# Re-ordering the prologue of the gated block: pinned SP loads, later row-scale of the first-half projections, and placement of the recurrent-gate weight split

A Trainium2 kernel in Tile, reviewed for correctness before it was run.

## The reference

~~~python
import math
import jax, jax.numpy as jnp
from jax import lax
import numpy as np
D_MODEL = 1024
BATCH = 1
SEQ = 512
DEPTH = 1
CHUNK = 64
LEFT_CHUNKS = 8
BAND = LEFT_CHUNKS + 1
N_HEADS = 16
HEAD_DIM = 64
D_ATTN = N_HEADS * HEAD_DIM
MAX_REL = 128
D_RNN = D_MODEL
N_RG_BLOCKS = 16
RG_BLOCK = D_RNN // N_RG_BLOCKS
CONV_W = 4
RG_C = 8.0
D_FF = ((8 * D_MODEL // 3 + 255) // 256) * 256
IN_COLS = 3 * D_ATTN + 2 * D_RNN + 2 * D_MODEL
EPS = 1e-6
NEG_INF = -1e30
kernel_name = "hybrid_chunked_attn_rglru_gated_block"
def rmsnorm(x, g):
    xf = x.astype(jnp.float32)
    var = jnp.mean(xf * xf, axis=-1, keepdims=True)
    return (xf * lax.rsqrt(var + EPS) * g.astype(jnp.float32)).astype(x.dtype)
def rel_bias_band(table):
    i = jnp.arange(CHUNK)[:, None]
    m = jnp.arange(BAND * CHUNK)[None, :]
    dist = i - m + LEFT_CHUNKS * CHUNK
    idx = jnp.clip(dist, -MAX_REL, MAX_REL) + MAX_REL
    return table[:, idx]
def chunked_band_attention(q, k, v, rel_table):
    B, S, _ = q.shape
    nc = S // CHUNK
    q = q.reshape(B, nc, CHUNK, N_HEADS, HEAD_DIM)
    k = k.reshape(B, nc, CHUNK, N_HEADS, HEAD_DIM)
    v = v.reshape(B, nc, CHUNK, N_HEADS, HEAD_DIM)
    pad = jnp.zeros((B, LEFT_CHUNKS, CHUNK, N_HEADS, HEAD_DIM), k.dtype)
    kp = jnp.concatenate([pad, k], axis=1)
    vp = jnp.concatenate([pad, v], axis=1)
    kb = jnp.concatenate([kp[:, j:j + nc] for j in range(BAND)], axis=2)
    vb = jnp.concatenate([vp[:, j:j + nc] for j in range(BAND)], axis=2)
    scale = 1.0 / math.sqrt(HEAD_DIM)
    s = jnp.einsum('bnqhd,bnkhd->bhnqk', q, kb).astype(jnp.float32) * scale
    s = s + rel_bias_band(rel_table).astype(jnp.float32)[None, :, None, :, :]
    key_chunk = jnp.arange(nc)[:, None] - LEFT_CHUNKS + (jnp.arange(BAND * CHUNK)[None, :] // CHUNK)
    valid = key_chunk >= 0
    s = jnp.where(valid[None, None, :, None, :], s, NEG_INF)
    p = jax.nn.softmax(s, axis=-1).astype(v.dtype)
    o = jnp.einsum('bhnqk,bnkhd->bnqhd', p, vb)
    return o.reshape(B, S, D_ATTN)
def causal_depthwise_conv(x, w, b):
    S = x.shape[1]
    xp = jnp.pad(x, ((0, 0), (CONV_W - 1, 0), (0, 0)))
    y = sum(xp[:, j:j + S] * w[j] for j in range(CONV_W))
    return y + b
def rg_lru(x, w_r, b_r, w_i, b_i, lam):
    B, S, D = x.shape
    xb = x.reshape(B, S, N_RG_BLOCKS, RG_BLOCK)
    r = jax.nn.sigmoid(jnp.einsum('bsnd,nde->bsne', xb, w_r).reshape(B, S, D) + b_r)
    i = jax.nn.sigmoid(jnp.einsum('bsnd,nde->bsne', xb, w_i).reshape(B, S, D) + b_i)
    log_a = -RG_C * r.astype(jnp.float32) * jax.nn.softplus(-lam.astype(jnp.float32))
    a = jnp.exp(log_a)
    mult = jnp.sqrt(-jnp.expm1(2.0 * log_a))
    bx = mult * (i * x).astype(jnp.float32)
    def combine(left, right):
        a1, b1 = left
        a2, b2 = right
        return a1 * a2, a2 * b1 + b2
    _, h = lax.associative_scan(combine, (a, bx), axis=1)
    return h.astype(x.dtype)
def setup_inputs(seed: int = 0) -> dict:
    key = jax.random.key(seed)
    ks = jax.random.split(key, 20)
    L = DEPTH
    def nrm(k, shape, fan_in):
        return jax.random.normal(k, shape, jnp.float32) * (fan_in ** -0.5)
    x = jax.random.normal(ks[0], (BATCH, SEQ, D_MODEL), jnp.float32)
    norm_mix_g = 1.0 + 0.05 * jax.random.normal(ks[1], (L, D_MODEL), jnp.float32)
    w_in = nrm(ks[2], (L, D_MODEL, IN_COLS), D_MODEL)
    b_merge = 0.01 * jax.random.normal(ks[3], (L, 2 * D_MODEL), jnp.float32)
    rel_table = 0.5 * jax.random.normal(ks[4], (L, N_HEADS, 2 * MAX_REL + 1), jnp.float32)
    w_attn_out = nrm(ks[5], (L, D_ATTN, D_MODEL), D_ATTN)
    conv_w = nrm(ks[6], (L, CONV_W, D_RNN), CONV_W)
    conv_b = 0.01 * jax.random.normal(ks[7], (L, D_RNN), jnp.float32)
    w_rg_r = nrm(ks[8], (L, N_RG_BLOCKS, RG_BLOCK, RG_BLOCK), RG_BLOCK)
    b_rg_r = 0.01 * jax.random.normal(ks[9], (L, D_RNN), jnp.float32)
    w_rg_i = nrm(ks[10], (L, N_RG_BLOCKS, RG_BLOCK, RG_BLOCK), RG_BLOCK)
    b_rg_i = 0.01 * jax.random.normal(ks[11], (L, D_RNN), jnp.float32)
    u = jax.random.uniform(ks[12], (L, D_RNN), jnp.float32, 0.9, 0.999)
    a0 = u ** (1.0 / RG_C)
    rg_lambda = jnp.log(a0) - jnp.log1p(-a0)
    w_rnn_out = nrm(ks[13], (L, D_RNN, D_MODEL), D_RNN)
    w_o = nrm(ks[14], (L, D_MODEL, D_MODEL), D_MODEL)
    norm_ffn_g = 1.0 + 0.05 * jax.random.normal(ks[15], (L, D_MODEL), jnp.float32)
    w_ffn_in = nrm(ks[16], (L, D_MODEL, 2 * D_FF), D_MODEL)
    w_ffn_out = nrm(ks[17], (L, D_FF, D_MODEL), D_FF)
    final_norm_g = 1.0 + 0.05 * jax.random.normal(ks[18], (D_MODEL,), jnp.float32)
    return {"x": x, "norm_mix_g": norm_mix_g, "w_in": w_in, "b_merge": b_merge,
            "rel_table": rel_table, "w_attn_out": w_attn_out, "conv_w": conv_w,
            "conv_b": conv_b, "w_rg_r": w_rg_r, "b_rg_r": b_rg_r, "w_rg_i": w_rg_i,
            "b_rg_i": b_rg_i, "rg_lambda": rg_lambda, "w_rnn_out": w_rnn_out, "w_o": w_o,
            "norm_ffn_g": norm_ffn_g, "w_ffn_in": w_ffn_in, "w_ffn_out": w_ffn_out,
            "final_norm_g": final_norm_g}
def reference(x, norm_mix_g, w_in, b_merge, rel_table, w_attn_out, conv_w, conv_b,
              w_rg_r, b_rg_r, w_rg_i, b_rg_i, rg_lambda, w_rnn_out, w_o,
              norm_ffn_g, w_ffn_in, w_ffn_out, final_norm_g):
    h = x
    splits = [D_ATTN, 2 * D_ATTN, 3 * D_ATTN, 3 * D_ATTN + D_RNN,
              3 * D_ATTN + 2 * D_RNN, 3 * D_ATTN + 2 * D_RNN + D_MODEL]
    for l in range(DEPTH):
        xn = rmsnorm(h, norm_mix_g[l])
        u = jnp.einsum('bsd,de->bse', xn, w_in[l])
        q, k, v, xr, gr, ga, gb = jnp.split(u, splits, axis=-1)
        ya = chunked_band_attention(q, k, v, rel_table[l]) @ w_attn_out[l]
        xc = causal_depthwise_conv(xr, conv_w[l], conv_b[l])
        hr = rg_lru(xc, w_rg_r[l], b_rg_r[l], w_rg_i[l], b_rg_i[l], rg_lambda[l])
        yb = (hr * jax.nn.gelu(gr)) @ w_rnn_out[l]
        gates = jax.nn.sigmoid(jnp.concatenate([ga, gb], axis=-1) + b_merge[l])
        g_a, g_b = jnp.split(gates, 2, axis=-1)
        h = h + (g_a * ya + g_b * yb) @ w_o[l]
        hn = rmsnorm(h, norm_ffn_g[l])
        gu = hn @ w_ffn_in[l]
        g, up = jnp.split(gu, 2, axis=-1)
        h = h + (jax.nn.silu(g) * up) @ w_ffn_out[l]
    return rmsnorm(h, final_norm_g)
_drawn_inputs = setup_inputs
def setup_inputs(seed=0):
    import zlib
    import numpy as np
    out = dict(_drawn_inputs(seed))
    spreads = {}
    factors = {'norm_mix_g': 2.9,
     'b_merge': 25.827,
     'conv_b': 3.199,
     'b_rg_r': 38.212,
     'b_rg_i': 34.542,
     'norm_ffn_g': 4.39}
    for name, (base, spread) in spreads.items():
        noise = np.random.default_rng([zlib.crc32(name.encode()), seed]).standard_normal(out[name].shape)
        drawn = base * np.exp(spread * noise) if base else spread * noise
        out[name] = __import__('jax').numpy.asarray(drawn.astype(out[name].dtype))
    for name, factor in factors.items():
        out[name] = (out[name] * factor).astype(out[name].dtype)
    return out
~~~

## The kernel before

This version passed the check below.

Parts that the change does not touch are left out, as marked.

~~~python
from contextlib import ExitStack
import concourse.bass as bass
import concourse.tile as tile
from concourse import mybir
from concourse._compat import with_exitstack
from concourse.masks import make_identity
F32 = mybir.dt.float32
F32R = mybir.dt.float32r
AF = mybir.ActivationFunctionType
ALU = mybir.AluOpType
PSUM = bass.MemoryType.PSUM
P = 128
D = 1024
S = 512
KT = D // P
NT = S // P
HEADS = 16
HD = 64
DFF = 2816
FT = DFF // P
MAXREL = 128
EPS = 1e-6
NEG = -1e30
GELU_C = 0.7978845608028654
GELU_A = 0.044715
C_Q, C_K, C_V, C_XR, C_GR, C_GA, C_GB = (i * D for i in range(7))
V_CW, V_CB, V_BR, V_BI, V_LAM, V_BM, V_GF = 0, 32, 40, 48, 56, 64, 80
NV = 88
CW = 256
N_PLAIN = 3
GROUP = 2
COPIES = [1] * 16
ADDS_AT = (9, 11, 13, 15)
ADDS = {"fg1": 1, "fg2": 1}
PAIR_TILES = 2 * (11 - N_PLAIN) - (4 - (N_PLAIN - 1))
@with_exitstack
def block_kernel(ctx: ExitStack, tc: tile.TileContext, x, norm_mix_g, w_in, b_merge, rel_table,
                 w_attn_out, conv_w, conv_b, w_rg_r, b_rg_r, w_rg_i, b_rg_i, rg_lambda,
                 w_rnn_out, w_o, norm_ffn_g, w_ffn_in, w_ffn_out, final_norm_g, out):
    nc = tc.nc
    pe, dve, act, pool, sp = nc.tensor, nc.vector, nc.scalar, nc.gpsimd, nc.sync
    def pool_of(name, bufs=1, side="left"):
        return tc.tile_pool(name=name, bufs=bufs, side=side, reuse_waits="tile")
# ... lines 44 to 47 left out
    top.tile([P, 120], F32, name="top_fill")
    cp = ctx.enter_context(pool_of("cp"))
    cp.tile([P, 8], F32, name="cp_fill")
# ... lines 51 to 58 left out
    ps = ctx.enter_context(tc.tile_pool(name="ps", bufs=2, space=PSUM))
    dr = ctx.enter_context(tc.tile_pool(name="dr", bufs=1, space=bass.MemoryType.DRAM))
    def f(ap):
        return ap.bitcast(F32)
    def mm_tile(name, tag="mm"):
        return ps.tile([P, S], F32, tag=tag, bufs=4 if tag == "mm" else 2, name=name)
    def mm3(o, sh, sl, mh, ml, start, stop, parts=False, tied=False):
        ins = pe.matmul(o, sh, mh, start=start, stop=False, skip_group_check=parts)
        if tied:
            tc.keep_in_program_order(ins)
        pe.matmul(o, sh, ml, start=False, stop=False, skip_group_check=parts)
        pe.matmul(o, sl, mh, start=False, stop=stop, skip_group_check=parts)
    def split(hi, lo, src):
        act.activation(hi, src, AF.Copy)
        dve.tensor_sub(lo, src, f(hi))
    def split_pair(o, src):
        split(o[:, 0], o[:, 1], src)
    def cols(src, col, width=CW):
        return (src, col, width)
    chunks = []
    index = {}
# ... lines 80 to 129 left out
    whole, every = slice(0, CW), slice(0, S)
    raws = {}
    extra = {}
    def load(name, k, pieces=1):
        _, parts, rows, kts = chunks[index[name]]
        wide = sum(width for *_, width in parts)
        n = min(4 * CW // wide, kts - k)
        at = rows + k * P
        raw = out_raw_home(name) if name[:2] == "fo" else wp.tile([P, n, wide], F32, tag="raw", bufs=3, name=f"raw_{name}_{k}")
        to = 0
        for src, col, width in parts:
            for a in range(0, n, n // pieces):
                b = a + n // pieces
                sp.dma_start(out=raw[:, a:b, to:to + width],
                             in_=src[at + a * P:at + b * P, col:col + width].rearrange("(k p) e -> p k e", p=P))
            to += width
        raws[name, k] = raw
    barrier = ["o_w11"]
    spare = [None]
# ... lines 149 to 151 left out
    def out_raw_home(name):
        n = raw_count[0] = raw_count[0] + (out_room[0] is not None)
        pl, bufs = (out_room[0], 2) if n % 5 in (2, 4) else (wp, 3)
        return pl.tile([P, 2, S], F32, tag="raw", bufs=bufs, name=f"raw_{name}")
    def out_home(name):
        n = out_count[0] = out_count[0] + 1
        pl, bufs = (wp, 4) if n % 7 in (1, 2, 3, 4) else (out_room[0], 3)
        return pl.tile([P, 2, 2, S], F32R, tag="whl", bufs=bufs, name=f"whl_{name}")
    lows = []
    def high_first(hi, lo, src):
        act.activation(hi, src, AF.Copy)
        lows.append(lambda: dve.tensor_sub(lo, src, f(hi)))
    def low_parts(n=0):
# ... lines 165 to 169 left out
    for g in groups:
        for kind in ("t1", "t2", "t3", "t4"):
            t = dr.tile([P, len(g), S], F32, name=f"out_{kind}_{g[0]}")
# ... lines 173 to 180 left out
    def out_copy(kind, g):
        tc.keep_in_program_order(sp.dma_start(out=out_t[kind, g[0]][0][:], in_=out_rows(g, *{"t1": (0, 1), "t2": (1, 1), "t3": (1, 1), "t4": (1, 0)}[kind])))
    def out_add(kind, g, after=None):
        if after is not None:
            cell = cp.tile([P, NT], F32, tag="lsum", bufs=2, name=f"cell_{kind}_{g[0]}")
            tc.keep_in_program_order(pool.tensor_copy(cell[:, 0:1], after))
        what = {"t1": lambda: out_rows(g, 0, 0), "t3": lambda: out_rows(g, 0, 1),
                "t2": lambda: out_t["t1", g[0]][0][:], "t4": lambda: out_t["t2", g[0]][0][:]}[kind]()
        tc.keep_in_program_order(pool.dma_start(out=out_t[kind, g[0]][0][:], in_=what, accum_op=ALU.add, max_dma_last_dim=4096))
    copies = [(out_copy, kind, g) for kinds in (("t1", "t3"), ("t2",), ("t4",)) for g in groups for kind in kinds]
    adds = [(out_add, kind, g) for kinds in (("t1", "t3"), ("t2",), ("t4",)) for g in groups for kind in kinds]
# ... lines 192 to 195 left out
    def out_sums(name, rows):
        kind, i = name.split("_")
        i = int(i)
        if kind == "t4":
            hl = spare[0].tile([P, 2, S], F32R, tag="act", bufs=13, name=f"whl_{name}")
        else:
            hl = out_home(name)
        if kind == "t4":
            if i not in t4_raw:
                raw = out_raw_home(name)
                for n, i_ in enumerate(paired[i - paired[0]:][:2]):
                    sp.dma_start(out=raw[:, n], in_=out_t_at("t4", i_))
                    t4_raw[i_] = raw[:, n]
            raw = t4_raw[i]
        else:
            raw = out_raw_home(name)
        if kind == "t12":
            sp.dma_start(out=raw[:, 0], in_=out_t_at("t1", i))
            sp.dma_start(out=raw[:, 1], in_=out_t_at("t2", i))
        elif kind == "t3b":
            sp.dma_start(out=raw[:, 0], in_=out_t_at("t3", i))
            sp.dma_start(out=raw[:, 1], in_=w_ffn_out[rows + P:rows + 2 * P, S:])
        else:
            low_parts()
            high_first(hl[:, 0], hl[:, 1], raw)
            return lambda part, k, at=every: hl[:, part, at]
        low_parts()
        high_first(hl[:, 0], hl[:, 1], raw[:])
        return lambda part, k, at=every: hl[:, part, k, at]
    v_t1, v_t2 = [], []
    def v_raw(kind, kh, half, u):
        raw = wp.tile([P, 2, S], F32, tag="raw", bufs=3, name=f"raw_v_{kind}_{kh}{half}{u}")
        at = kh * S + u * CW
        for n, gr in enumerate(v_groups[half]):
            sp.dma_start(out=raw[:, :, n * CW:(n + 1) * CW],
                         in_=w_in[at:at + CW, C_V + gr * CW:C_V + (gr + 1) * CW].rearrange("(k p) e -> p k e", p=P))
        return raw[:]
    def v_weight_sums(u):
        b11, b12, b22 = v_raw("t", 0, 0, u), v_raw("t", 0, 1, u), v_raw("t", 1, 1, u)
        t1, t2 = (aw.tile([P, 2, S], F32, tag="v", bufs=4, name=f"v_t{n}_{u}")[:] for n in (1, 2))
# ... lines 236 to 239 left out
    def v_weights(kind):
        hl = [wp.tile([P, 2, 2, S], F32R, tag="whl", bufs=4, name=f"whl_v_{kind}_{u}") for u in range(2)]
        for u in range(2):
# ... lines 243 to 246 left out
            elif kind == "t3":
                src = v_raw(kind, 0, 0, u)
                tc.keep_in_program_order(dve.tensor_sub(src, v_t2[u], src))
            else:
                src = v_raw(kind, int(kind[1]) - 1, int(kind[2]) - 1, u)
# ... lines 252 to 255 left out
    kept_sums = {(w, n): dr.tile([2, P, D], F32, name=f"{w}_t{n}") for w, n in (("o", 1), ("o", 2), ("f", 1), ("f", 2), ("f", 3))}
    kept_parts = {(w, n): dr.tile([2, P, 2 * D], F32, name=f"{w}_hl{n}") for w, n in (("o", 3), ("o", 4), ("f", 4))}
    def kept_block(dst, w, kh, half, u):
        at = kh * S + u * CW
        sp.dma_start(out=dst, in_={"o": w_o, "f": w_ffn_in}[w][at:at + CW, half * S:half * S + S].rearrange("(k p) e -> p k e", p=P))
    def sums_kept(pl, w, u):
        tiles = [pl.tile([P, 2, S], F32R, tag=f"b{n}", name=f"{w}_b{n}_{u}")[:] for n in range(4)]
        b11, b12, b21, b22 = (f(b) for b in tiles)
        for n, b in enumerate((b11, b12, b21, b22)):
            kept_block(b, w, n // 2, n % 2, u)
        tc.keep_in_program_order(dve.tensor_sub(b12, b12, b11))
        dve.tensor_sub(b22, b22, b12)
        dve.tensor_sub(b11, b22, b11)
        dve.tensor_sub(b21, b21, b22)
        for n, b in ((1, b12), (2, b22), (3, b11)):
            if (w, n) in kept_sums:
                sp.dma_start(out=kept_sums[w, n][u], in_=b.rearrange("p k e -> p (k e)"))
        for n, hi, lo in ((3, tiles[1], tiles[0]), (4, tiles[3], tiles[2])):
            if (w, n) not in kept_parts:
                continue
            act.activation(hi, f(lo), AF.Copy)
            dve.tensor_sub(lo, f(lo), f(hi))
            for part, o in enumerate((hi, lo)):
                sp.dma_start(out=kept_parts[w, n][u][:, part * D:(part + 1) * D], in_=f(o).rearrange("p k e -> p (k e)"))
    o_room = []
    def kept_weights(w, kind):
        if (w, kind) == ("f", "t4"):
            hl = [[sums_room.tile([P, 2, S], F32R, tag=f"t{1 + u}{part}", bufs=1, name=f"whl_f_t4_{u}{part}") for part in range(2)]
                  for u in range(2)]
            for u in range(2):
                for part in range(2):
                    ins = sp.dma_start(out=f(hl[u][part][:]).rearrange("p k e -> p (k e)"), in_=kept_parts[w, 4][u][:, part * D:(part + 1) * D])
                    if u == part == 0:
                        tc.keep_in_program_order(ins)
            return lambda part, k: hl[k // 2][part][:, k % 2]
        pl, bufs = (o_room[0], 2) if w == "o" and kind in ("w11", "t2", "t4") else (wp, 4)
        hl = [pl.tile([P, 2, 2, S], F32R, tag="whl", bufs=bufs, name=f"whl_{w}_{kind}_{u}") for u in range(2)]
        for u in range(2):
            if kind[0] == "t" and (w, int(kind[1])) in kept_parts:
                sp.dma_start(out=f(hl[u][:]).rearrange("p a k e -> p (a k e)"), in_=kept_parts[w, int(kind[1])][u])
                continue
            raw = wp.tile([P, 2, S], F32, tag="raw", bufs=3, name=f"raw_{w}_{kind}_{u}")
            if kind[0] == "w":
                kept_block(raw[:], w, int(kind[1]) - 1, int(kind[2]) - 1, u)
            else:
                sp.dma_start(out=raw[:].rearrange("p k e -> p (k e)"), in_=kept_sums[w, int(kind[1])][u])
# ... lines 302 to 308 left out
    def f_raw(unit, kind, kh, side, u):
# ... lines 310 to 312 left out
        raw = pl.tile([P, 2, S], F32, tag="raw", bufs=bufs, name=f"raw_{unit}_{kind}_{kh}{side}{u}")
# ... lines 314 to 317 left out
    def f_sum(unit, n, u, a, b):
        t = f_sums[n, u] = sums_room.tile([P, 2, S], F32, tag=f"t{n}{u}", bufs=1, name=f"t{n}_{unit}_{u}")[:, :, 0:f_side(unit)]
        return dve.tensor_sub(t, a, b)
    def f_weights(unit, kind):
        hl = [wp.tile([P, 2, 2, S], F32R, tag="whl", bufs=4, name=f"whl_{unit}_{kind}_{u}")[:, :, :, 0:f_side(unit)]
# ... lines 323 to 346 left out
    def prefetch(n):
        while len(made) < min(n, len(chunks), index.get(barrier[0], len(chunks))):
# ... lines 349 to 364 left out
            for k in range(0, kts, step):
                n_ = min(step, kts - k)
                if name in extra:
                    hl = extra[name].tile([P, 2, n_, wide], F32R, tag="whl", bufs=4, name=f"whl_{name}_{k}")
                elif name[:2] == "fo":
                    hl = out_home(name)
                else:
                    hl = wp.tile([P, 2, n_, wide], F32R, tag="whl", bufs=4, name=f"whl_{name}_{k}")
# ... lines 373 to 390 left out
    xt = [nm.tile([P, D], F32, name=f"x{t}") for t in range(NT)]
    for t in range(2):
        sp.dma_start(out=xt[t][:], in_=x[t * P:(t + 1) * P, :])
    idle = tg_.tile([P, S], mybir.dt.bfloat16, tag="tg", name="idle")
    dve.memset(idle[:], 0.0)
    busy = ps.tile([P, S], F32, tag="mm", bufs=4, name="busy")
    for _ in range(8):
        tc.keep_in_program_order(pe.matmul(busy[:], idle[:, 0:P], idle[:], start=True, stop=True))
    gm_r = nm.tile([8, P], F32, name="gm_r")
    act.dma_start(out=gm_r[:], in_=norm_mix_g.rearrange("(t p) -> t p", p=P))
    ident = cp.tile([P, P], F32, name="ident")
    make_identity(nc, ident[:])
    eps_t = cp.tile([P, 1], F32, name="eps_t")
    dve.memset(eps_t[:], EPS)
    warm = cp.tile([P, 1], F32, name="warm")
# ... lines 406 to 411 left out
    wrg_raw = nm.tile([P, 8, 2, 64], F32, name="wrg_raw")
    vr = nm.tile([NV, P], F32, name="vr")
# ... lines 414 to 420 left out
    tab = nm.tile([HEADS, 2 * MAXREL + 1], F32, name="tab")
    act.dma_start(out=tab[:], in_=rel_table)
    def rstd(ssq, name):
        sd = cp.tile([P, 1], F32, tag="sd", bufs=4, name=f"sd_{name}")
        act.activation(sd[:], ssq, AF.Sqrt, bias=eps_t[:], scale=1.0 / D)
        rs = cp.tile([P, 1], F32, tag="rs", bufs=4, name=f"rs_{name}")
        dve.reciprocal(rs[:], sd[:])
        return rs
    def norm_half(pl, src, ssq, g, dst, half, name, whole_of, then=None, between=None, order=(0, 2, 4, 6), banks=None):
        xs = []
        for i in range(2):
            t = 2 * half + i
            rs = rstd(ssq[t], f"{name}{t}")
            xsc = pl.tile([P, D], F32, tag="xs", bufs=2, name=f"xs_{name}{t}")
# ... lines 435 to 438 left out
        for jp in order:
            if between:
                between(jp)
            pts = (banks(jp) if banks else
                   [ps.tile([P, 256], F32, tag=tag, bufs=2, name=f"pt_{name}{half}_{jp + j}") for j, tag in enumerate("ts")])
# ... lines 444 to 459 left out
    def features(pl, tag, name):
        t = pl.tile([P, KT, 2, S], F32R, tag=tag, name=name)
        return t, [t[:, k] for k in range(KT)]
    gm = cp.tile([P, 8], F32, name="gm")
    xn_all, xnT = features(xnp, "xn", "xnT")
    vc = cp.tile([P, NV], F32, name="vc")
    hb = cp.tile([P, 32], F32, name="hb")
    gf = vc[:, V_GF:V_GF + 8]
    def vectors():
        vp = ps.tile([P, S], F32, tag="t", bufs=2, name="vp")
        tc.keep_in_program_order(pe.transpose(vp[:, 0:NV], vr[:], ident[0:NV, 0:NV]))
        dve.tensor_copy(vc[:], vp[:, 0:NV])
        pool.tensor_scalar(hb[:, 0:16], vc[:, V_BR:V_BR + 16], 0.5, None, ALU.mult)
        pool.tensor_scalar(hb[:, 16:32], vc[:, V_BM:V_BM + 16], 0.5, None, ALU.mult)
    def softplus_neg():
        lam = vc[:, V_LAM:V_LAM + 8]
        al = cp.tile([P, 8], F32, name="sp_al")
        act.activation(al[:], lam, AF.Abs)
        e = cp.tile([P, 8], F32, name="sp_e")
        act.activation(e[:], al[:], AF.Exp, scale=-1.0)
        e2 = cp.tile([P, 8], F32, name="sp_e2")
        dve.tensor_scalar(e2[:], e[:], 2.0, None, ALU.add)
        r = cp.tile([P, 8], F32, name="sp_r")
        dve.reciprocal(r[:], e2[:])
        s = cp.tile([P, 8], F32, name="sp_s")
        pool.tensor_mul(s[:], e[:], r[:])
        s2 = cp.tile([P, 8], F32, name="sp_s2")
        pool.tensor_mul(s2[:], s[:], s[:])
        poly = cp.tile([P, 8], F32, name="sp_p")
# ... lines 489 to 495 left out
        neg = cp.tile([P, 8], F32, name="sp_n")
# ... lines 497 to 499 left out
        sp2 = cp.tile([P, 8], F32, name="sp2")
        pool.tensor_scalar(sp2[:], neg[:], 2.0, None, ALU.mult)
        sp4 = cp.tile([P, 8], F32, name="spm4")
# ... lines 503 to 505 left out
    def junk_of(pl, tag, bufs, name):
        return pl.tile([P, D], F32, tag=tag, bufs=bufs, name=f"junk_{name}")
    def row_sums(half):
        return (cp.tile([P, 4], F32, tag="ssq", bufs=4, name=f"ssq{half}"),
                cp.tile([P, 2], F32, tag="sd", bufs=4, name=f"sd_mix{half}"),
                cp.tile([P, 2], F32, tag="rs", bufs=4, name=f"rs_mix{half}"))
    def first_sum(half, q, sd, rs):
        a = xt[2 * half]
        junk = junk_of(nm, "junk", 1, f"a{half}")
        act.activation(junk[:], a[:], AF.Square, accum_out=q[:, 0:1])
        act.activation(sd[:, 0:1], q[:, 0:1], AF.Sqrt, bias=eps_t[:], scale=1.0 / D)
        dve.reciprocal(rs[:, 0:1], sd[:, 0:1])
    def second_sum(half, q):
        b = xt[2 * half + 1]
# ... lines 520 to 526 left out
    def scaled_tiles(half):
        return [nm.tile([P, D], F32, tag="xs", bufs=2, name=f"xs_mix{2 * half + i}") for i in range(2)]
    def second_rows(half, xs, rs, sd):
        dve.reciprocal(rs[:, 1:2], sd[:, 1:2])
        for at in (slice(0, 256), slice(256, S)):
            scaled_rows(half, 1, xs, rs, at)
    def scaled_rows(half, i, xs, rs, at, eng=None):
        dst, src = xs[i][:, at], xt[2 * half + i][:, at]
        if eng is act:
            act.activation(dst, src, AF.Copy, scale=rs[:, i:i + 1])
        else:
            dve.tensor_scalar(dst, src, rs[:, i:i + 1], None, ALU.mult)
    def banks_of(half, jp):
        return [ps.tile([P, 256], F32, tag=tag, bufs=2, name=f"pt_mix{half}_{jp}{tag}") for tag in "ts"]
    def transposed(half, xs, jp, pts, at=0):
        for j in (at, 1 - at):
            for i in range(2):
                tc.keep_in_program_order(
                    pe.transpose(pts[j][:, i * P:(i + 1) * P], xs[i][:, (jp + j) * P:(jp + j + 1) * P], ident[:]))
    def turned_by_rows(half, xs, jps, between):
        sets = [banks_of(half, jp) for jp in jps]
        for i in range(2):
            for jp, pts in zip(jps, sets):
                for j in range(2):
                    tc.keep_in_program_order(
                        pe.transpose(pts[j][:, i * P:(i + 1) * P], xs[i][:, (jp + j) * P:(jp + j + 1) * P], ident[:]))
            if i == 0:
# ... lines 554 to 568 left out
    def chunk_in_parts(name):
        tiles = [wp.tile([P, 2, 4, CW], F32R, tag="whl", bufs=4, name=f"whl_{name}_{k}") for k in (0, 4)]
        def part(k, n, eng, high=None):
            if (name, k - k % 4) not in raws:
                load(name, k - k % 4)
            at = slice(k % 4, k % 4 + n)
            hi, lo, src = tiles[k // 4][:, 0, at], tiles[k // 4][:, 1, at], raws[name, k - k % 4][:, at]
            if high:
                high.tensor_copy(hi, src)
            else:
                act.activation(hi, src, AF.Copy)
            eng.tensor_sub(lo, src, f(hi))
            if at.stop == 4:
                raws.pop((name, k - k % 4))
        made.append(lambda part_, k, at: tiles[k // 4][:, part_, k % 4, at])
        return part
    first = {}
    def first_half(name, ks, tied=False):
        for c in range(2):
            if (name, c) not in first:
                first[name, c] = mm_tile(f"po_{name}_{c}")
        for k in ks:
            for c in range(2):
                at = slice(c * P, (c + 1) * P)
                whl = made[index[name]]
                mm3(first[name, c][:, 0:256], whl(0, k, at), whl(1, k, at),
                    xnT[k][:, 0, 0:256], xnT[k][:, 1, 0:256], k == 0, k == KT - 1, tied=tied)
    spread_kk = [None]
    rs_d = dr.tile([2, P], F32, name="rs_d")
    def by_token(rs):
        sp.dma_start(out=rs_d[:].rearrange("i p -> p i"), in_=rs[:])
        b = spread_kk[0] = qkp.tile([P, 8, 256], F32, tag="kk", bufs=1, name="rs_b")
        src = rs_d[0:1, 0:P]
        tc.keep_in_program_order(sp.dma_start(
            out=b[:, 4], in_=bass.AP(tensor=src.tensor, offset=src.offset, ap=[[0, P], [1, 256]])))
        return b[:, 4:5]
    def gates_loaded():
        for n, w in enumerate((w_rg_r, w_rg_i)):
            pairs = w.rearrange("(t two) d e -> two d t e", two=2)
            sp.dma_start(out=wrg_raw[0:64, :, n, :], in_=pairs[0])
            sp.dma_start(out=wrg_raw[64:128, :, 1 - n, :], in_=pairs[1])
    wholes = {}
    def halves_of(k, part):
        return xn_all[:, k:k + 4, part, 0:256]
    def whole_of(k):
        wholes[k] = spread_kk[0][:, 0:4] if k else qkp.tile([P, 4, 256], F32, tag="qk", bufs=1, name="whole0")[:]
        dve.tensor_add(wholes[k], f(halves_of(k, 0)), f(halves_of(k, 1)))
    def scaled_whole(k, rs_b):
        dve.tensor_mul(wholes[k], wholes[k], rs_b.to_broadcast([P, 4, 256]))
    def split_whole(k):
        act.activation(halves_of(k, 0), wholes[k], AF.Copy)
        dve.tensor_sub(halves_of(k, 1), wholes[k], f(halves_of(k, 0)))
    def scaled_first_half(name, rs_b):
        for c in range(2):
            po = first[name, c][:, 0:256]
            dve.tensor_mul(po, po, rs_b[:, 0])
    begun = {}
    def second_half(name, n):
        begun[name] = n
        for k in range(n):
            for c in range(2):
                at, whl = slice(c * P, (c + 1) * P), made[index[name]]
                mm3(first[name, c][:, 256:S], whl(0, k, at), whl(1, k, at),
                    xnT[k][:, 0, 256:S], xnT[k][:, 1, 256:S], k == 0, False, tied=True)
    def first_pair(name, k0):
        for c in range(2):
            if (name, c) not in first:
                first[name, c] = mm_tile(f"po_{name}_{c}")
        order = [(0, 0, k0), (0, 1, k0), (0, 0, k0 + 1), (0, 1, k0 + 1), (1, 0, k0), (1, 0, k0 + 1)]
        if k0 == 0:
            order[1:3] = order[2:0:-1]
        for xp, wpart, k in order:
            for c in range(2):
                ins = pe.matmul(first[name, c][:, 0:256], made[index[name]](wpart, k, slice(c * P, (c + 1) * P)),
                                xnT[k][:, xp, 0:256], start=k + xp + wpart == 0, stop=k + xp == KT)
                tc.keep_in_program_order(ins)
    wrg = rw2.tile([P, 2, 8, P], F32R, bufs=1, name="wrg")
    with tc.manual_schedule(engines={mybir.EngineType.Activation, mybir.EngineType.DVE, mybir.EngineType.Pool}):
        q, sd, rs0 = row_sums(0)
        gm_p = ps.tile([P, S], F32, tag="mm", bufs=4, name="gm_p")
        pts = turned_by_rows(0, xt, (0, 2), lambda: tc.keep_in_program_order(
            pe.transpose(gm_p[:, 0:8], gm_r[:], ident[0:8, 0:8])))
        first_sum(0, q, sd, rs0)
        second_sum(0, q)
        xr0 = chunk_in_parts("xr0")
        xr0(0, 2, dve, dve)
        act.copy(gm[:], gm_p[:, 0:8])
        parted(0, 0, pts[0])
        first_pair("xr0", 0)
        xr0(2, 2, dve)
        load("gr0", 4)
        parted(0, 2, pts[1])
        pts = turned(0, xt, 4)
        first_pair("xr0", 2)
        pts += turned(0, xt, 6)
        xr0(4, 2, dve)
        parted(0, 4, pts[0])
        first_pair("xr0", 4)
        gr0 = chunk_in_parts("gr0")
        root_of_second(0, q, sd)
        dve.reciprocal(rs0[:, 1:2], sd[:, 1:2])
        xr0(6, 2, dve)
        parted(0, 6, pts[1])
        rs_b = by_token(rs0)
        gates_loaded()
        first_pair("xr0", 6)
        gr0(0, 4, dve)
        first_half("gr0", range(0, 4))
        xs = scaled_tiles(1)
        q, sd, rs = row_sums(1)
        first_sum(1, q, sd, rs)
        second_sum(1, q)
        scaled_rows(1, 0, xs, rs, low)
        gr0(4, 4, dve)
        root_of_second(1, q, sd)
        scaled_rows(1, 0, xs, rs, high)
        second_rows(1, xs, rs, sd)
        scaled_rows(1, 1, xs, rs, high, act)
        first_half("gr0", range(4, 7))
        whole_of(0)
        vectors()
        pts = [banks_of(1, 0)]
        for jp in (0, 2):
            if jp:
                pts.append(banks_of(1, 2))
            transposed(1, xs, jp, pts[-1], 1 if jp else 0)
        first_half("gr0", range(7, 8), True)
        parted(1, 0, pts[0])
        parted(1, 2, pts[1])
        scaled_whole(0, rs_b)
        act.activation(wrg[:, 0], wrg_raw[:].rearrange("p t a e -> p t (a e)"), AF.Copy)
        scaled_first_half("xr0", rs_b)
        whole_of(4)
        sp2, spm4 = softplus_neg()
        pool.tensor_sub(wrg[:, 1], wrg_raw[:].rearrange("p t a e -> p t (a e)"), f(wrg[:, 0]))
        second_half("xr0", 3)
        pts = turned(1, xs, 4, 6)
        parted(1, 4, pts[0])
        parted(1, 6, pts[1])
        split_whole(0)
        scaled_whole(4, rs_b)
        scaled_first_half("gr0", rs_b)
        split_whole(4)
    ext = nm.tile([HEADS, 640], F32, tag="junk", bufs=1, name="ext")
    ext_d = dr.tile([HEADS, 640], F32, name="ext_d")
# ... lines 714 to 716 left out
    def bias_tile(h):
        b = aw.tile([P, S], F32, tag="bias", bufs=2, name=f"bias{h}")
        src = ext_d[h:h + 1, 0:S]
        band = bass.AP(tensor=src.tensor, offset=src.offset, ap=[[1, P], [1, S]])
        sp.dma_start(out=b[:], in_=band)
        pool.memset(b[64:128, 448:512], NEG)
        return b
# ... lines 724 to 727 left out
    def conv_in(j, po_xr):
        xc = rw.tile([P, S], F32, tag="xc", name=f"xc{j}")
# ... lines 730 to 736 left out
    def conv_out(j, xc):
        xch = rw2.tile([P, 2, S], F32R, tag="xch", name=f"xch{j}")
        act.activation(xch[:, 0], xc[:], AF.Copy)
        pool.tensor_sub(xch[:, 1], xc[:], f(xch[:, 0]))
        return xch
# ... lines 742 to 745 left out
    def gelu_in(j, po_gr):
        g = rw.tile([P, S], F32, tag="g", name=f"g{j}")
# ... lines 748 to 757 left out
    def rnn_gate_products(j, xch, tag):
        pos = [ps.tile([P, S], F32, tag=tag, bufs=4 if tag == "mm" else 2, name=f"rg{j}_{n}") for n in range(2)]
        for n, (wp_, xp) in enumerate(((0, 0), (1, 0), (0, 1))):
            for po, rows in zip(pos, (slice(0, HD), slice(HD, P))):
                ins = pe.matmul(po[:], wrg[rows, wp_, j], xch[rows, xp], start=n == 0, stop=n == 2)
                if j == n == 0:
                    tc.keep_in_program_order(ins)
        return pos
    def rnn_gates(j, xc, pos, g):
        gates = []
        for n in range(2):
            gt = rw.tile([P, S], F32, tag=f"gt{n}", bufs=(2, 3)[n], name=f"gt{j}_{n}")
# ... lines 770 to 775 left out
        if j % 2 == 0:
            u_pairs.append(rw.tile([P, 2, S], F32, tag="u", bufs=2, name=f"u{j}"))
# ... lines 778 to 781 left out
        a = rw.tile([P, S], F32, tag="a", bufs=3, name=f"a{j}")
# ... lines 783 to 786 left out
    def rnn_scan(j, u, a, ti, g):
# ... lines 788 to 790 left out
        if j % 2 == 0:
            rnn_pairs.append(rnp.tile([P, 2, 2, S], F32R, tag="big", bufs=4, name=f"rnn{j}"))
        o = rnn_pairs[-1][:, j % 2]
        act.activation(o[:, 0], u, AF.Copy)
        pool.tensor_sub(o[:, 1], u, f(o[:, 0]))
        return o
# ... lines 797 to 807 left out
    def tile_of(name, c, tag="mm", ahead=1):
        whl = weights(name, ahead)
        if (name, c) in first:
            po = first[name, c]
            project(po, whl, c, xnT, 256, S, begun.get(name, 0))
        else:
# ... lines 814 to 816 left out
    def z_tiles(w, js):
        for j in js:
            late = w == "a" and j >= 4
            t = zp.tile([P, 2, S], F32, tag="late" if late else f"z{w}{j}", bufs=2 if late else 1, name=f"z{w}{j}")
# ... lines 821 to 829 left out
    with tc.manual_schedule(engines={mybir.EngineType.Activation, mybir.EngineType.DVE}):
        po = [tile_of("xr0", c, ahead=0) for c in range(2)]
        prefetch(index["ga0"] + 1)
        xc = [conv_in(0, po[0])]
        conv_taps(0, po[0], xc[0])
        xc.append(conv_in(1, po[1]))
        xch = [conv_out(0, xc[0])]
        conv_taps(1, po[1], xc[1])
        po = [tile_of("gr0", c, ahead=0) for c in range(2)]
        g = [gelu_in(0, po[0])]
        xch.append(conv_out(1, xc[1]))
        g.append(gelu_in(1, po[1]))
        prefetch(index["gb0"] + 1)
        for c in range(2):
            gelu_out(g[c], po[c])
# ... lines 845 to 871 left out
    def q_tile(pr):
        po = mm_tile(f"po_q{pr}")
        project(po, weights(f"qk{pr}"), 0, xnT)
        q = qk_pool(pr).tile([P, 2, S], F32R, tag="qk", bufs=1, name=f"q{pr}")
        for e in range(2):
            own, other = halves(e)
            src = backwards(po[own, :])
            act.activation(blocks(q[own, e]), src, AF.Copy, scale=0.125)
            dve.scalar_tensor_tensor(blocks(q[other, e]), src, 0.125, blocks(f(q[own, e])), ALU.mult, ALU.subtract)
        qk[pr] = [q]
    def k_tile(pr):
        po = mm_tile(f"po_k{pr}")
        project(po, weights(f"qk{pr}"), 1, xnT)
        kk = qk_pool(pr).tile([P, 2, 2, S], F32R, tag="kk", bufs=1, name=f"k{pr}")
        kh, kl = kk[:, 0], kk[:, 1]
        for e in range(2):
            own, other = halves(e)
            act.activation(kh[own, e], po[own, :], AF.Copy)
            dve.tensor_sub(kl[own, e], po[own, :], f(kh[own, e]))
            act.activation(kh[other, e], po[own, :], AF.Copy)
            pool.tensor_copy(kl[other, e], kl[own, e])
        qk[pr].append(kk)
# ... lines 894 to 903 left out
    def x_sums():
        s, s3 = (zp.tile([P, 4, 256], F32, tag="late", bufs=2, name=f"v_s{n}")[:] for n in (1, 3))
        out = {}
        def parted(key, src):
            pl, tag = (aw, "v") if key == "s4" else (aw2, "pt")
            hi, lo = (pl.tile([P, 4, 256], F32R, tag=tag, bufs=4, name=f"v_{key}{n}") for n in "hl")
            split(hi[:], lo[:], src)
            out[key] = hi, lo
        def chain(dst, first_, *rest):
            (op, one, two) = first_
            tc.keep_in_program_order(op(dst, one, two))
            for op, one in rest:
                op(dst, dst, one)
# ... lines 917 to 924 left out
    def v_pairs(gr, half):
        if gr in v_groups[0]:
            o = aw.tile([P, 2, S], F32R, tag="v", bufs=4, name=f"v{gr}_{half}")[:]
        elif gr == v_groups[1][0]:
            o = v_big[0][:, half]
        else:
            o = zp.tile([P, 2, S], F32R, tag="late", bufs=2, name=f"v{gr}_{half}")[:]
# ... lines 932 to 934 left out
    def v_all(sums):
# ... lines 936 to 947 left out
        def keep(o, banks):
            for a in range(2):
                act.activation(o[:, a], banks[a][:], AF.Copy)
        def given(half, side, src):
            for a in range(2):
# ... lines 953 to 962 left out
        keeps = [rnp.tile([P, 2, 2, S], F32, tag="big", bufs=4, name=f"v_keep{n}") for n in range(2)]
        v_big.append(rnp.tile([P, 2, 2, S], F32R, tag="big", bufs=4, name="v_big"))
# ... lines 965 to 982 left out
    def scores(h):
# ... lines 984 to 986 left out
        lsum = cp.tile([P, NT], F32, tag="lsum", bufs=2, name=f"l{h}")
        nmax = cp.tile([P, NT], F32, tag="nmax", bufs=2, name=f"m{h}")
        rl = cp.tile([P, NT], F32, tag="rl", bufs=2, name=f"rl{h}")
        prob = [aw2.tile([P, (qb + 1) * P], F32, tag=f"p{qb}", name=f"p{h}_{qb}") for qb in range(NT)]
        low = ps.tile([P, S], F32, tag="s", bufs=2, name=f"s{h}_01")
        scs = [low[:, 0:P], low[:, 256:512], mm_tile(f"s{h}_2"), ps.tile([P, S], F32, tag="s", bufs=2, name=f"s{h}_3")]
# ... lines 993 to 1017 left out
    def transposed(h, prob):
        pp = [aw2.tile([P, 2, S], F32R, tag="pt", bufs=4, name=f"pp{h}_{i}") for i in range(3)]
        for i, kbs in enumerate(((0,), (1,), (2, 3))):
            pt = mm_tile(f"pT{h}_{i}") if i == 2 else ps.tile([P, S], F32, tag="t", bufs=2, name=f"pT{h}_{i}")
# ... lines 1022 to 1031 left out
    def weigh(h, pp):
        pr, e = divmod(h, 2)
        own, other = halves(e)
        if e == 0:
            oacc.append(tg_.tile([P, S], F32, tag="tg", name=f"oacc{pr}"))
# ... lines 1037 to 1045 left out
        if e == 1:
            if pr % 2 == 0:
                aT_pairs.append(rnp.tile([P, 2, 2, S], F32R, tag="big", bufs=4, name=f"aT{pr}"))
# ... lines 1049 to 1089 left out
    for j in range(KT):
# ... lines 1091 to 1097 left out
        if j < 4:
            s3 = tg_.tile([P, 256], F32, tag="tg", name=f"ms3_{j}")
# ... lines 1100 to 1114 left out
    ht = [hp.tile([P, D], F32, name=f"h{t}") for t in range(NT)]
# ... lines 1116 to 1118 left out
    bl = {(kh, half): hnp.tile([P, 2, 4, 256], F32R, name=f"hn{kh}{half}") for kh, half in ((0, 0), (1, 0), (1, 1))}
    x32 = [x32p.tile([P, 2, S], F32, name=f"x32_{i}") for i in range(4)]
# ... lines 1121 to 1127 left out
    q2 = [cp.tile([P, 2], F32, name=f"hsq2_{t}") for t in range(NT)]
# ... lines 1129 to 1136 left out
    def o_add(banks, half, cc, last=False):
        for a in range(2):
# ... lines 1139 to 1143 left out
            if last:
                junk = tg_.tile([P, S], F32, tag="tg", name=f"hj{t}_{cc}")
                act.activation(junk[:], hs, AF.Square, accum_out=q2[t][:, cc:cc + 1])
    def o_rows(half):
        for a in range(2):
            t = 2 * half + a
            q = cp.tile([P, 1], F32, tag="ssq", bufs=4, name=f"hsq{t}")
# ... lines 1151 to 1183 left out
    def act_tile(i):
        if i not in act2:
            act2[i] = acp.tile([P, 2, S], F32, tag="act", name=f"act{i}")
        return act2[i]
    bt = {n: btp.tile([P, 2, 4, 256], F32R, name=f"bt{n}") for n in ("s1", "s2", "s3", "s4")}
# ... lines 1189 to 1210 left out
    def f_keep(pl, unit, name, **kw):
        t = pl.tile([P, 2, S], F32, name=f"keep_{unit}_{name}", **kw)
# ... lines 1213 to 1245 left out
    for t in range(NT):
        o = acp.tile([P, 2, S], F32, tag="act", name=f"sg0_{t}")
# ... lines 1248 to 1264 left out
    ss = {n: acp.tile([P, 4, 256], F32, tag="act", name=f"sum_{n}") for n in ("s1", "s2", "s3", "s4")}
# ... lines 1266 to 1293 left out
    def split_act(i):
        o = act2[i]
        if i == 0:
            hi = acp.tile([P, 2, S], F32R, tag="act", bufs=13, name=f"act_hi{i}")
        else:
            hi = sums_room.tile([P, 2, S], F32R, tag=("t10", "t11", "t20", "t21")[i - 1], bufs=1, name=f"act_hi{i}")
        lo = acp.tile([P, 2, S], F32R, tag="act", bufs=13, name=f"act_lo{i}")
# ... lines 1301 to 1307 left out
    for unit in f_units[1:]:
# ... lines 1309 to 1316 left out
        elif unit[1] == "g":
            sg = {(t, side): sc.tile([P, S], F32, tag="sg", bufs=8, name=f"sg{n}_{t}{side}")[:, 0:f_side(unit)]
# ... lines 1319 to 1354 left out
    osq = [cp.tile([P, 4], F32, name=f"osq{t}") for t in range(NT)]
# ... lines 1356 to 1358 left out
    def pair_tile(i, name):
        if spare_tags:
            return sums_room.tile([P, 2, 2, 256], F32R, tag=spare_tags.pop(), bufs=1, name=f"{name}{i}")
        return ohp[0].tile([P, 2, 2, 256], F32R, tag="act", bufs=PAIR_TILES, name=f"{name}{i}")
# ... lines 1363 to 1365 left out
    def a_sums(i):
        o, right_[i] = act2[i], pair_tile(i, "right")
        s = tg_.tile([P, 2, 256], F32, tag="tg", name=f"s_{i}")
# ... lines 1369 to 1389 left out
    def h_sum(cc, t, po, i, at=every):
        hs = ht[t][:, cc * S + at.start:cc * S + at.stop]
        dve.tensor_add(hs, po, hs)
        junk = tg_.tile([P, S], F32, tag="tg", name=f"oj{t}_{i}")
        act.activation(junk[:, at], hs, AF.Square, accum_out=osq[t][:, i:i + 1])
    scaled = {}
    def h_scale(cc, t, at=every):
        if t not in scaled:
            scaled[t] = ohp[0].tile([P, D], F32, tag="act", bufs=PAIR_TILES, name=f"hg{t}")
# ... lines 1399 to 1401 left out
    def out_norm(t, i):
        part = cp.tile([P, 1], F32, tag="part", bufs=5, name=f"part{t}_{i}")
        dve.tensor_scalar(part[:], osq[t][:, i:i + 1], 1.0 / D, parts[t][:, 0:1] if i else EPS, ALU.mult, ALU.add)
        parts[t] = part
    def h_norm(t, i):
        o = scaled[t]
        sd = cp.tile([P, 1], F32, tag="sd", bufs=4, name=f"osd{t}")
        act.activation(sd[:], osq[t][:, i:i + 1], AF.Sqrt, bias=parts[t][:], scale=1.0 / D)
        rs = cp.tile([P, 1], F32, tag="rs", bufs=4, name=f"ors{t}")
# ... lines 1411 to 1415 left out
    def bank(tag, name):
        return ps.tile([P, S], F32, tag=tag, bufs=4 if tag == "mm" else 2, name=name)
# ... lines 1418 to 1420 left out
    with tc.manual_schedule(engines={mybir.EngineType.PE, mybir.EngineType.DVE, mybir.EngineType.Activation}):
# ... lines 1422 to 1506 left out
        g_fin = acp.tile([P, D], F32, tag="act", bufs=13, name="g_fin")
# ... lines 1508 to 1553 left out
_INS = ["x", "norm_mix_g", "w_in", "b_merge", "rel_table", "w_attn_out", "conv_w", "conv_b", "w_rg_r", "b_rg_r",
        "w_rg_i", "b_rg_i", "rg_lambda", "w_rnn_out", "w_o", "norm_ffn_g", "w_ffn_in", "w_ffn_out", "final_norm_g"]
def kernel(**inputs):
# ... lines 1557 to 1561 left out
    for name in _INS:
# ... lines 1563 to 1566 left out
        args.append(nc.dram_tensor(f"in_{name}_dram", a.shape, mybir.dt.from_np(a.dtype), kind="ExternalInput").ap())
    args.append(nc.dram_tensor("out_0_dram", (S, D), F32, kind="ExternalOutput").ap())
# ... lines 1569 to 1573 left out
~~~

## The change

The change shortens the critical path between the first normalisation and the first projections. It pins the `gr0` load, the reciprocal-norm round trip and the gate-weight loads to their program order on the SP queue. The per-token scale of the first 256 columns of `xr0` and `gr0` moves out of the prologue and is applied to each PSUM tile just before its first consumer. The rounding copy of the recurrent-gate weights moves later on the Scalar engine, so that it no longer sits in front of the work that feeds the matmuls.

~~~diff
--- before.py
+++ after.py
@@ -129,9 +129,9 @@
     made = []
     whole, every = slice(0, CW), slice(0, S)
     raws = {}
     extra = {}
-    def load(name, k, pieces=1):
+    def load(name, k, pieces=1, tied=False):
         _, parts, rows, kts = chunks[index[name]]
         wide = sum(width for *_, width in parts)
         n = min(4 * CW // wide, kts - k)
         at = rows + k * P
@@ -139,10 +139,12 @@
         to = 0
         for src, col, width in parts:
             for a in range(0, n, n // pieces):
                 b = a + n // pieces
-                sp.dma_start(out=raw[:, a:b, to:to + width],
-                             in_=src[at + a * P:at + b * P, col:col + width].rearrange("(k p) e -> p k e", p=P))
+                ins = sp.dma_start(out=raw[:, a:b, to:to + width],
+                                   in_=src[at + a * P:at + b * P, col:col + width].rearrange("(k p) e -> p k e", p=P))
+                if tied:
+                    tc.keep_in_program_order(ins)
             to += width
         raws[name, k] = raw
     barrier = ["o_w11"]
     spare = [None]
@@ -595,19 +597,19 @@
                     xnT[k][:, 0, 0:256], xnT[k][:, 1, 0:256], k == 0, k == KT - 1, tied=tied)
     spread_kk = [None]
     rs_d = dr.tile([2, P], F32, name="rs_d")
     def by_token(rs):
-        sp.dma_start(out=rs_d[:].rearrange("i p -> p i"), in_=rs[:])
+        tc.keep_in_program_order(sp.dma_start(out=rs_d[:].rearrange("i p -> p i"), in_=rs[:]))
         b = spread_kk[0] = qkp.tile([P, 8, 256], F32, tag="kk", bufs=1, name="rs_b")
         src = rs_d[0:1, 0:P]
         tc.keep_in_program_order(sp.dma_start(
             out=b[:, 4], in_=bass.AP(tensor=src.tensor, offset=src.offset, ap=[[0, P], [1, 256]])))
         return b[:, 4:5]
     def gates_loaded():
         for n, w in enumerate((w_rg_r, w_rg_i)):
             pairs = w.rearrange("(t two) d e -> two d t e", two=2)
-            sp.dma_start(out=wrg_raw[0:64, :, n, :], in_=pairs[0])
-            sp.dma_start(out=wrg_raw[64:128, :, 1 - n, :], in_=pairs[1])
+            tc.keep_in_program_order(sp.dma_start(out=wrg_raw[0:64, :, n, :], in_=pairs[0]))
+            tc.keep_in_program_order(sp.dma_start(out=wrg_raw[64:128, :, 1 - n, :], in_=pairs[1]))
     wholes = {}
     def halves_of(k, part):
         return xn_all[:, k:k + 4, part, 0:256]
     def whole_of(k):
@@ -617,12 +619,10 @@
         dve.tensor_mul(wholes[k], wholes[k], rs_b.to_broadcast([P, 4, 256]))
     def split_whole(k):
         act.activation(halves_of(k, 0), wholes[k], AF.Copy)
         dve.tensor_sub(halves_of(k, 1), wholes[k], f(halves_of(k, 0)))
-    def scaled_first_half(name, rs_b):
-        for c in range(2):
-            po = first[name, c][:, 0:256]
-            dve.tensor_mul(po, po, rs_b[:, 0])
+    def scaled_first_half(po):
+        dve.tensor_mul(po[:, 0:256], po[:, 0:256], rs_b[:, 0])
     begun = {}
     def second_half(name, n):
         begun[name] = n
         for k in range(n):
@@ -655,9 +655,9 @@
         act.copy(gm[:], gm_p[:, 0:8])
         parted(0, 0, pts[0])
         first_pair("xr0", 0)
         xr0(2, 2, dve)
-        load("gr0", 4)
+        load("gr0", 4, tied=True)
         parted(0, 2, pts[1])
         pts = turned(0, xt, 4)
         first_pair("xr0", 2)
         pts += turned(0, xt, 6)
@@ -695,20 +695,18 @@
         first_half("gr0", range(7, 8), True)
         parted(1, 0, pts[0])
         parted(1, 2, pts[1])
         scaled_whole(0, rs_b)
-        act.activation(wrg[:, 0], wrg_raw[:].rearrange("p t a e -> p t (a e)"), AF.Copy)
-        scaled_first_half("xr0", rs_b)
         whole_of(4)
         sp2, spm4 = softplus_neg()
         pool.tensor_sub(wrg[:, 1], wrg_raw[:].rearrange("p t a e -> p t (a e)"), f(wrg[:, 0]))
         second_half("xr0", 3)
         pts = turned(1, xs, 4, 6)
         parted(1, 4, pts[0])
         parted(1, 6, pts[1])
         split_whole(0)
+        act.activation(wrg[:, 0], wrg_raw[:].rearrange("p t a e -> p t (a e)"), AF.Copy)
         scaled_whole(4, rs_b)
-        scaled_first_half("gr0", rs_b)
         split_whole(4)
     ext = nm.tile([HEADS, 640], F32, tag="junk", bufs=1, name="ext")
     ext_d = dr.tile([HEADS, 640], F32, name="ext_d")
     pool.tensor_copy(ext[:, 0:384], tab[:, 256:257].to_broadcast([HEADS, 384]))
@@ -829,16 +827,20 @@
     conv = {}
     with tc.manual_schedule(engines={mybir.EngineType.Activation, mybir.EngineType.DVE}):
         po = [tile_of("xr0", c, ahead=0) for c in range(2)]
         prefetch(index["ga0"] + 1)
+        scaled_first_half(po[0])
         xc = [conv_in(0, po[0])]
         conv_taps(0, po[0], xc[0])
+        scaled_first_half(po[1])
         xc.append(conv_in(1, po[1]))
         xch = [conv_out(0, xc[0])]
         conv_taps(1, po[1], xc[1])
         po = [tile_of("gr0", c, ahead=0) for c in range(2)]
+        scaled_first_half(po[0])
         g = [gelu_in(0, po[0])]
         xch.append(conv_out(1, xc[1]))
+        scaled_first_half(po[1])
         g.append(gelu_in(1, po[1]))
         prefetch(index["gb0"] + 1)
         for c in range(2):
             gelu_out(g[c], po[c])
~~~

## The check

The check is the build for the chip, then a run in the instruction-level simulator with its race detector on. The run must end, and the outputs must be finite and agree with the reference within bounds. The ways it can end:

A. it passes
B. a data race: two accesses to the same memory (SBUF, PSUM or DRAM) that nothing orders, a PSUM bank conflict among them
C. a semaphore race: a wait that different increments can meet, or an increment or clear that is not ordered with a wait and can change what the wait sees
D. deadlock or hang: instructions wait on each other for ever, whether the build finds the cycle, the simulator stops, or the run times out
E. NaN or inf turns up in an output or on the way
F. wrong values: finite, but they differ from the reference by more than the check allows
G. a read of memory that was never written or still holds another tile's data, or an access out of bounds
H. the build refuses the kernel: no space, an operand or instruction that the hardware rules do not allow, or a check of the builder such as low-precision accumulation
I. the chip stops the program with an error

## The review, before the run

**Gate weights `wrg` (least trust).** The tile `wrg = rw2.tile([P, 2, 8, P], F32R, bufs=1, name="wrg")` holds a high part `wrg[:, 0]` and a low part `wrg[:, 1]`.

Before the change, `act.activation(wrg[:, 0], wrg_raw..., AF.Copy)` came first. `pool.tensor_sub(wrg[:, 1], wrg_raw..., f(wrg[:, 0]))` followed a few lines later. Tile saw a write and then a read, and made Pool wait for ACT.

After the change the code order is `softplus_neg()`, the `pool.tensor_sub`, `second_half("xr0", 3)`, `turned`, two `parted` calls, `split_whole(0)`, and only then the `act.activation` that writes `wrg[:, 0]`. The Pool subtraction was not moved with it.

Tile derives dependencies from the order in which instructions are traced. At the subtraction no writer of `wrg[:, 0]` exists, so Pool gets no wait on ACT. The later ACT write is instead made to wait for Pool's read. `manual_schedule` covers both Activation and Pool, and the data dependency itself forbids swapping them back.

The subtraction is also the first write of the tile, so it is what gives `wrg` its slot. Its second operand is 8 × 128 = 1024 fp32 per partition of a slot that nothing has filled. No earlier tile of this tag left a usable copy, and no shown line between the allocation and the subtraction writes it. The simulator holds NaN there, or bytes that an earlier tile owns.

If execution continued, `wrg[:, 1]` would be NaN. `rnn_gate_products` uses it as the stationary operand in its second pass (`(1, 0)`), so every recurrent gate would be poisoned.

**Moved row scale.** `scaled_first_half(po)` reads `rs_b`, a local of the enclosing function assigned by `rs_b = by_token(rs0)` before any call. Each of the four tiles is scaled once: two `xr0` tiles and two `gr0` tiles. Each scale precedes its `conv_in` or `gelu_in`, and all DVE work there is in program order. Safe.

**PSUM bits under the later scale.** The `xr0` and `gr0` second halves now open with `start` in columns 256:512 before columns 0:256 are scaled. The Trainium skill's PSUM page says that such a start clears written-bits over the bank but keeps the data. The first-half groups have already finished, so nothing accumulates onto them again, and DVE reads valid sums. PE and DVE touch the same tile, so Tile orders them.

**Lifetime of `rs_b`.** It lives in `spread_kk[0]`, tag `kk`, `bufs=1`, at index 4. `wholes[4]` uses indices 0:4, so the two do not overlap. The later reads only delay the release. The next user of the tag in that pool, `k_tile`, comes after them in code. No cycle seen.

**Pinned SP DMAs.** `load("gr0", 4, tied=True)` needs a `raw` slot out of three. The first `xr0` raw tile is finished by `xr0(2, 2, dve)`, which is traced just before. `by_token` waits for the `rs0` reciprocals. The four `gates_loaded` DMAs wait on no later work, and they cover both partition halves and both gate indices of `wrg_raw`. The DRAM write of `rs_d` precedes its broadcast read. No deadlock found.

**ACT waiting for Pool.** The late copy waits for Pool's subtraction, which follows `softplus_neg`. The ACT work inside `softplus_neg` is earlier in ACT order. No cycle, and the read and the later write are ordered, so this is not a race.

**Shapes and numerics.** `po[:, 0:256]` times `rs_b[:, 0]` is [P, 256] on both sides, as before. The multiplication is unchanged.

The first failure is the read of `wrg[:, 0]` before its writer. The main alternative is that it is reported as the NaN it produces.

A 2%, B 2%, C 1%, D 2%, E 26%, F 3%, G 60%, H 3%, I 1%

Forecast: G

## The result

The version read memory that it had not written, or went out of bounds.

~~~text
RuntimeError: Attempt to read data for sbuf tensor wrg_170 (id: 25) accessed memory that's uninitialized
~~~

## The repair

A later version passed the same check. Against the failing version:

~~~diff
--- before.py
+++ after.py
@@ -692,25 +692,25 @@
             if jp:
                 pts.append(banks_of(1, 2))
             transposed(1, xs, jp, pts[-1], 1 if jp else 0)
         first_half("gr0", range(7, 8), True)
         parted(1, 0, pts[0])
         parted(1, 2, pts[1])
         scaled_whole(0, rs_b)
         whole_of(4)
         sp2, spm4 = softplus_neg()
-        pool.tensor_sub(wrg[:, 1], wrg_raw[:].rearrange("p t a e -> p t (a e)"), f(wrg[:, 0]))
         second_half("xr0", 3)
         pts = turned(1, xs, 4, 6)
         parted(1, 4, pts[0])
         parted(1, 6, pts[1])
         split_whole(0)
         act.activation(wrg[:, 0], wrg_raw[:].rearrange("p t a e -> p t (a e)"), AF.Copy)
+        pool.tensor_sub(wrg[:, 1], wrg_raw[:].rearrange("p t a e -> p t (a e)"), f(wrg[:, 0]))
         scaled_whole(4, rs_b)
         split_whole(4)
     ext = nm.tile([HEADS, 640], F32, tag="junk", bufs=1, name="ext")
     ext_d = dr.tile([HEADS, 640], F32, name="ext_d")
     pool.tensor_copy(ext[:, 0:384], tab[:, 256:257].to_broadcast([HEADS, 384]))
     pool.tensor_copy(ext[:, 384:640], tab[:, 255::-1])
     act.dma_start(out=ext_d[:], in_=ext[:])
     def bias_tile(h):
         b = aw.tile([P, S], F32, tag="bias", bufs=2, name=f"bias{h}")
@@ -770,23 +770,27 @@
                 act.activation(gt[blk * HD:blk * HD + HD], po[at:at + HD], AF.Tanh,
                                bias=hb[at:at + HD, 8 * n + j:8 * n + j + 1], scale=0.5)
             gates.append(gt)
         tr, ti = gates
         if j % 2 == 0:
             u_pairs.append(rw.tile([P, 2, S], F32, tag="u", bufs=2, name=f"u{j}"))
         u = u_pairs[-1][:, j % 2]
         act.activation(u, tr[:], AF.Tanh, bias=sp2[:, j:j + 1], scale=sp2[:, j:j + 1])
         act.activation(tr[:], tr[:], AF.Exp, bias=spm4[:, j:j + 1], scale=spm4[:, j:j + 1])
-        dve.scalar_tensor_tensor(u, tr[:], 1.0, u, ALU.add, ALU.mult)
+        ins = dve.scalar_tensor_tensor(u, tr[:], 1.0, u, ALU.add, ALU.mult)
+        if j < 2:
+            tc.keep_in_program_order(ins)
         a = rw.tile([P, S], F32, tag="a", bufs=3, name=f"a{j}")
         pool.tensor_scalar(a[:], u, -1.0, 1.0, ALU.mult, ALU.add)
         dve.scalar_tensor_tensor(u, u, 2.0, u, ALU.subtract, ALU.mult)
-        dve.scalar_tensor_tensor(ti[:], ti[:], 1.0, xc[:], ALU.add, ALU.mult)
+        ins = dve.scalar_tensor_tensor(ti[:], ti[:], 1.0, xc[:], ALU.add, ALU.mult)
+        if j < 2:
+            tc.keep_in_program_order(ins)
         return j, u, a, ti, g
     def rnn_scan(j, u, a, ti, g):
         dve.scalar_tensor_tensor(ti[:], ti[:], 0.5, u, ALU.mult, ALU.mult)
         dve.tensor_tensor_scan(u, a[:], ti[:], 0.0, ALU.mult, ALU.add)
         dve.scalar_tensor_tensor(u, u, 0.5, g[:], ALU.mult, ALU.mult)
         if j % 2 == 0:
             rnn_pairs.append(rnp.tile([P, 2, 2, S], F32R, tag="big", bufs=4, name=f"rnn{j}"))
         o = rnn_pairs[-1][:, j % 2]
         act.activation(o[:, 0], u, AF.Copy)
~~~

## Which parts matter

Each of these was run through the same check:

- the repair without its part at lines 779 to 779 (from `dve.scalar_tensor_tensor(u, tr[:], 1.0, u, ALU.add, ALU.mult)`) of the failing version: passed the check
- the repair without its part at lines 783 to 783 (from `dve.scalar_tensor_tensor(ti[:], ti[:], 1.0, xc[:], ALU.add, ALU.mult)`) of the failing version: passed the check
- only the part of the repair at lines 701 to 701 (from `pool.tensor_sub(wrg[:, 1], wrg_raw[:].rearrange("p t a e -> p t (a e)"`) of the failing version: read memory that it had not written, or went out of bounds, as before
- only the part of the repair at lines 708 to 708 (from `scaled_whole(4, rs_b)`) of the failing version: read memory that it had not written, or went out of bounds, as before
- only the part of the repair at lines 779 to 779 (from `dve.scalar_tensor_tensor(u, tr[:], 1.0, u, ALU.add, ALU.mult)`) of the failing version: read memory that it had not written, or went out of bounds, as before
- only the part of the repair at lines 783 to 783 (from `dve.scalar_tensor_tensor(ti[:], ti[:], 1.0, xc[:], ALU.add, ALU.mult)`) of the failing version: read memory that it had not written, or went out of bounds, as before

## Why

**The fault.** `wrg` holds a high part, `wrg[:, 0]`, and a low part, `wrg[:, 1]`. The low part is the raw weight minus the rounded high part, so it needs the high part first.

Before the change, `act.activation(wrg[:, 0], wrg_raw[:].rearrange("p t a e -> p t (a e)"), AF.Copy)` stood ahead of `pool.tensor_sub(wrg[:, 1], wrg_raw[:].rearrange("p t a e -> p t (a e)"), f(wrg[:, 0]))`. The change moved the copy to a place after `split_whole(0)`. The subtraction stayed behind `softplus_neg()`.

In the new code order Pool therefore reads `wrg[:, 0]` first, and ACT writes it later. Dependencies follow the order in which the code traces instructions. Pool got no wait on the ACT copy, because that write had not been traced yet. The later ACT write became a write after a read. Both engines are under `manual_schedule`, and that write-after-read dependency keeps the copy behind the subtraction.

The subtraction is also the first shown write into `wrg`. Its last operand covers 8 × 128 = 1024 fp32 values per partition that nothing had filled. The tool stopped with "Attempt to read data for sbuf tensor wrg_170 (id: 25) accessed memory that's uninitialized".

The message names the tensor but not the instruction. That the reader is this subtraction follows from the code order and from the runs below.

**What cures it.** The repair deletes the early subtraction and puts the same line directly after the ACT copy. Pool then has a traced write to wait for. This restores the producer before the consumer, so it is a cure and does not merely quiet the check.

The two halves of the move are needed together, and the runs show it:

- With only the deletion, the check failed as before. No subtraction is left, so `wrg[:, 1]` has no writer in the code shown, while `rnn_gate_products` still uses `wrg[rows, wp_, j]` with `wp_` equal to 1. That this matmul is the reader there is an inference, since that run's message is not printed.
- With only the insertion, the check failed as before. The early subtraction still runs and still reads an unwritten high part.

**What has nothing to do with it.** The two `tc.keep_in_program_order(ins)` additions for `j < 2` in the gate code touch `u` and `ti`, not `wrg`. The repair passed with either one of them left out, and neither one alone helped. The repair without both at once, which is the bare move of the subtraction, was not run; the evidence gives no reason for it to fail.

The other parts of the change stay in the passing version: the pinned SP DMAs, the later `scaled_first_half(po)` calls, and the later place of the ACT copy. The later place of the copy was harmless once the subtraction followed it.

## On a chip

Yes, by inference from the code: Pool would subtract whatever bytes the slot of `wrg[:, 0]` held, and ACT would then write the correct high part over them. The low part would be wrong unless those bytes happened to equal the high part, and the second pass in `rnn_gate_products` would feed it into every recurrent gate; no skill page says what unwritten SBUF holds, so the size of the error is open.

## The review in hindsight

The review was right on both the cause and the letter. The deciding step was to list the new code order around `wrg` and see that "The Pool subtraction was not moved with it". It then asked what a dependency tracker can know at that point: "At the subtraction no writer of `wrg[:, 0]` exists, so Pool gets no wait on ACT."

Two further steps separated the letter from its neighbours. The review saw that the late ACT write is ordered after the read, which rules out a race. It also saw that the subtraction is the first write of the tile, so that nothing valid is in the slot, which points to an unwritten read.

It left 26% on a NaN report, as a second way for the same read to surface. The tool refused the read itself.

## What to carry to other kernels

When a producer is moved later in a traced kernel, search the lines it passed over for every reader of its output, on all engines, move those too, and repeat the search for what they write. Automatic synchronisation orders accesses as they are traced: a reader placed before its writer gets no wait on that writer and turns the pair into a write after a read. For a value split into high and low parts, treat the rounding copy and the subtraction as one unit, since the low part reads the high part.
